# A change to a kernel

A Trainium2 kernel in raw Bass. Each change is traced through the code before it is run; then its result is given, and at the end why.

## The inputs

From the reference program:

~~~python
D_MODEL = 1024
BATCH = 1
SEQ = 512
DEPTH = 2
DEC_BATCH = 8
DEC_SEQ = 8
PAST_LEN = 256
PAGE_SIZE = 128
HEAD_DIM = 64
N_MOBA_HEADS = 4
N_SWA_HEADS = 4
SWA_GROUPS = ((128, 1), (512, 4), (2048, 16))
N_SWA_GROUPS = len(SWA_GROUPS)
N_ATTN_HEADS = N_MOBA_HEADS + N_SWA_GROUPS * N_SWA_HEADS
ATTN_IN = 3 * N_ATTN_HEADS * HEAD_DIM
ATTN_OUT = (N_MOBA_HEADS + N_SWA_HEADS) * HEAD_DIM
MOBA_BLOCK = 256
MOBA_TOPK = 3
Q_BLOCK = 128
ROPE_THETA = 10000.0
GLA_HEADS = 4
GLA_DK = D_MODEL // 2 // GLA_HEADS
GLA_DV = D_MODEL // GLA_HEADS
GLA_RANK = 16
GLA_TAU = 16.0
GLA_CHUNK = 64
GLA_IN = 2 * GLA_HEADS * GLA_DK + 2 * GLA_HEADS * GLA_DV
D_FF = 2816
CONV_W = 3
N_EVEN = (DEPTH + 1) // 2
N_ODD = DEPTH // 2
DN_ALPHA = (2.0 * DEPTH) ** 0.25
DN_BETA = (8.0 * DEPTH) ** -0.25
LN_EPS = 1e-5
RMS_EPS = 1e-6
kernel_name = "moba_dilated_gla_convffn_deepnorm_step"
~~~

The reference program's inputs, by name, type and shape:

~~~text
x_prompt: float32 [1, 512, 1024]
x_sample: float32 [8, 8, 1024]
cache_moba_kv: float32 [1, 20, 128, 2, 4, 64]
state_swa0_kv: float32 [1, 8, 128, 2, 4, 64]
state_swa1_kv: float32 [1, 8, 256, 2, 4, 64]
state_swa2_kv: float32 [1, 8, 256, 2, 4, 64]
state_gla: float32 [1, 8, 4, 128, 256]
state_ffn_conv: float32 [2, 8, 2, 5632]
page_table: int32 [8, 2]
attn_w_in: float32 [1, 1024, 3072]
attn_w_out: float32 [1, 512, 1024]
gla_w_in: float32 [1, 1024, 3072]
gla_w_a1: float32 [1, 1024, 16]
gla_w_a2: float32 [1, 16, 512]
gla_b_a: float32 [1, 512]
gla_norm_g: float32 [1, 256]
gla_w_out: float32 [1, 1024, 1024]
ln_mix_g: float32 [2, 1024]
ln_mix_b: float32 [2, 1024]
ffn_w_up: float32 [2, 1024, 5632]
ffn_conv_w: float32 [2, 3, 5632]
ffn_conv_b: float32 [2, 5632]
ffn_w_down: float32 [2, 2816, 1024]
ln_ffn_g: float32 [2, 1024]
ln_ffn_b: float32 [2, 1024]
~~~

## The kernel

This version passes the check below. Parts that the changes do not touch are left out, as marked.

~~~python
from contextlib import ExitStack
import concourse.bass as bass
from concourse import mybir
F32 = mybir.dt.float32
F32R = mybir.dt.float32r
I32 = mybir.dt.int32
U8 = mybir.dt.uint8
ALU = mybir.AluOpType
ACT = mybir.ActivationFunctionType
AXX = mybir.AxisListType.X
P = 128
D = 1024
KD = D // P
NP = 512
SEQS, T_NEW = 8, 8
NS = SEQS * T_NEW
NT = NP + NS
TILES = [(0, P), (P, P), (2 * P, P), (3 * P, P), (NP, NS)]
NTILE = len(TILES)
PQ = NP // P
HALF = 512
SPLIT = NT // 2
PRE = NP - SPLIT
HD = 64
# ... lines 25 to 28 left out
SIDE = 2 * SEQS + 4
UP_RUNS = [(1, 0), (0, 0), (1, 1), (0, 1)]
TAIL = 2 + 2 * SEQS
# ... lines 32 to 35 left out
GH, GK, GV = 4, 128, 256
NLEV = 7
# ... lines 38 to 43 left out
NBLK = 7
# ... lines 45 to 49 left out
UNIT = 2048
UNITS = ([("attn_in", c, NTILE) for c in range(12)] + [("attn_out", c, NTILE) for c in range(2)]
# ... lines 52 to 55 left out
UNIT_NO = {(k, c): n for n, (k, c, _) in enumerate(UNITS)}
STEPS_BEFORE = [sum(s for _, _, s in UNITS[:n]) for n in range(len(UNITS) + 1)]
# ... lines 58 to 86 left out
def decayed_of(m):
    h, l = divmod(m, NLEV + 1)
    return None if l == NLEV else h * NLEV + l
LEVEL_STEPS = GH * (NLEV + 1)
# ... lines 91 to 99 left out
class Count:
    def __init__(self, sem):
        self.sem, self.n = sem, 0
    def one(self):
        self.n += 1
        return 1
def build_program(nc, io):
    with ExitStack() as ctx:
        def sb(name, shape, dt=F32):
            return ctx.enter_context(nc.sbuf_tensor(name, shape, dt))
        def sem(name):
            return ctx.enter_context(nc.semaphore(name))
        SBUF_FIRST = 16512
        def at_place(name, shape, first, dt=F32):
            return nc.alloc_sbuf_tensor_at(name, shape, dt, offset=SBUF_FIRST + 4 * first)
# ... lines 115 to 120 left out
        w_lo = at_place("w_lo", [P, 2, UNIT], 23552, F32R)
        ident = at_place("ident", [P, P], 27648)
        ln_stats = at_place("ln_stats", [P, NTILE, 2, 6], 27776)
        ln_mv = at_place("ln_mv", [P, NTILE, 2], 27840)
        ln_sd = at_place("ln_sd", [P, NTILE, 2], 27856)
        eps_ln = at_place("eps_ln", [P, 2], 27872)
        page_ids = at_place("page_ids", [1, 16], 27880, I32)
        arena = at_place("arena", [P, 24592], 27904)
# ... lines 129 to 135 stand in the diff
        xTh = xh_reg[:, :].rearrange("p (k n) -> p k n", k=KD)
        xTl = xl_reg[:, :].rearrange("p (k n) -> p k n", k=KD)
        def cut(region, at, n):
            return region[:, at:at + n]
# ... lines 140 to 152 stand in the diff
        small = cut(arena, 19712, 216)
        mx = small[:, 0:64].rearrange("p (n g) -> p n g", g=4)
# ... lines 155 to 184 left out
        g_v = cut(arena, 0, 5120).rearrange("p (t c) -> p t c", t=NTILE)
        g_r = cut(arena, 5120, 5120).rearrange("p (t c) -> p t c", t=NTILE)
        g_q = cut(arena, 10240, GH * NT).rearrange("p (h n) -> p h n", h=GH)
# ... lines 188 to 191 left out
        att = [cut(arena, at, NT) for at in (18304, 18880, 20064, 20640)]
        from_start = [lev_e[:, i] for i in range(2)]
# ... lines 194 to 200 left out
        g_rs = g_small[:, 20:40].rearrange("p (t h) -> p t h", t=NTILE)
        g_ba = g_small[:, 40:44]
        g_norm = cut(arena, 19776, GV)
# ... lines 204 to 209 left out
        g_qb = pair_of(0, NT)
# ... lines 211 to 213 left out
        g_qz = [x[:, 0:SEQS * NS].rearrange("p (s n) -> p s n", s=SEQS) for x in qz_places]
        g_qz_own = [x.rearrange("p (s n) -> p s n", s=SEQS)[:, :, 0:T_NEW] for x in qz_places]
        g_kz = [x.rearrange("p (s n) -> p s n", s=SEQS) for x in pair_of(4736, SEQS * P)]
        g_state = pair_of(6784, GV)
        g_sst = [x.rearrange("p (s n) -> p s n", s=SEQS)
                 for x in (cut(gla_side, 7296, SEQS * GV), cut(arena, 21560, SEQS * GV))]
        squares = cut(gla_side, 9344, GV)
        gb_of = [gb, gb, cut(arena, 10240, 2 * D).rearrange("p (a c) -> p a c", a=2), gb]
        x_loaded = [sem(f"x_loaded{t}") for t in range(NTILE)]
# ... lines 223 to 232 left out
        steps = sem("steps")
        turned = sem("turned")
        turned_out = sem("turned_out")
        vec = sem("vec")
# ... lines 237 to 253 left out
        sc_done = sem("sc_done")
        so_scaled = sem("so_scaled")
# ... lines 256 to 262 stand in the diff
        ln_root = sem("ln_root")
        ln_done = sem("ln_done")
# ... lines 265 to 276 left out
        s_state_out = [sem(f"s_state_out{i}") for i in range(2)]
        decays = sem("decays")
# ... lines 279 to 281 left out
        gates = sem("gates")
# ... lines 283 to 285 left out
        lev_zero = sem("lev_zero")
        lev_diff = sem("lev_diff")
        lev_exp = sem("lev_exp")
        lev_ready = sem("lev_ready")
# ... lines 290 to 292 left out
        go_done = sem("go_done")
        gs_done = sem("gs_done")
        sq_done = sem("sq_done")
        go_read = sem("go_read")
        gs_read = sem("gs_read")
        y_ready = sem("y_ready")
# ... lines 299 to 306 left out
        BATCH_BEFORE_SAMPLE = UP0 + 4 * sum(P_BATCH) + PQ
# ... lines 308 to 312 left out
        BATCH_O = [UP0 + 4 * sum(P_BATCH[:qi + 1]) + qi for qi in range(PQ)]
        LO_BATCHES = ([b for b in range(TURNS_X)] + BATCH_O
# ... lines 315 to 320 stand in the diff
        block = ctx.enter_context(nc.Block())
        def unit_source(n):
            kind, c, _ = UNITS[n]
            if kind in ("attn_in", "gla_vr", "gla_out"):
                w = {"attn_in": io["attn_w_in"], "gla_vr": io["gla_w_in"], "gla_out": io["gla_w_out"]}[kind][0]
# ... lines 326 to 335 left out
            src = w[k0 * P:(k0 + kn) * P, c0:c0 + cn].rearrange("(k p) c -> p k c", p=P)
            dst = raw[:, n % 2, 0:unit_width(n)].rearrange("p (k c) -> p k c", k=kn)[:, :, 0:cn]
            return [(dst[:, a:a + kn // 2, :], src[:, a:a + kn // 2, :]) for a in (0, kn // 2)]
# ... lines 339 to 341 left out
        def _(sp):
            def load_unit(n):
                if n >= 2:
# ... lines 345 to 354 stand in the diff
            sp.dma_start(page_ids[:, :], io["page_table"].rearrange("s (g o) -> o (s g)", o=1)).then_inc(pages_loaded, 16)
            for n in range(2, 14):
                load_unit(n)
            sp.wait_ge(turned, TURNS_X)
            sp.dma_start(s_mask, io["sample_masks"][:, 0, :]).then_inc(smask_loaded, 16)
            sp.wait_ge(pages_loaded, 16)
            def cache_rows(s, what):
                def to(b, n):
                    return k_stage[s % 2][:, b:b + n, :] if what == 0 else values_of[s][:, b:b + n, :]
                done = k_cached[s % 2] if what == 0 else v_cached[s // 4]
                if what == 0 and s >= 2:
                    sp.wait_ge(turned, keys_turned(s - 2))
                for pg in range(2):
                    page = sp.value_load(page_ids[0:1, 2 * s + pg:2 * s + pg + 1], min_val=0,
                                         max_val=io["cache_moba_kv"].shape[1] - 1)
                    src = io["cache_moba_kv"][0, bass.ds(page, 1), :, what].rearrange("o r h d -> r o (h d)")
                    sp.dma_start(to(pg, 1), src).then_inc(done, 16)
                for g in range(3):
                    src = io[f"state_swa{g}_kv"][0, s, :, what].rearrange("(b r) h d -> r b (h d)", r=P)
                    sp.dma_start(to(CACHE_BLOCK[g + 1], GROUP_PAST[g + 1] // P), src).then_inc(done, 16)
            for s in range(2):
                cache_rows(s, 0)
            sp.wait_ge(steps, STEPS_BEFORE[12])
            for s in range(4):
                cache_rows(s, 1)
            for g in range(3):
                rows = io[f"state_swa{g}_kv"].shape[2]
                sp.dma_start(io[f"swa{g}_s"][0, :, 0:rows - T_NEW].rearrange("s r a h d -> s (r a h d)"),
                             io[f"state_swa{g}_kv"][0, :, T_NEW:rows].rearrange("s r a h d -> s (r a h d)")).then_inc(kv_stored, 16)
            for s in range(2, SEQS):
                cache_rows(s, 0)
                if s in (4, 5):
                    sp.wait_ge(turned, BATCH_O[PQ - 1] + 1)
                    cache_rows(s, 1)
            sp.wait_ge(s_read, 16 * 4 + 4)
            sp.dma_start(s_mask, io["sample_masks"][:, 1, :]).then_inc(smask_loaded, 16)
# ... lines 391 to 399 stand in the diff
                                 .rearrange("q o c -> q (o c)")).then_inc(gb_loaded, 16)
            def ffn_up(l):
                for a, (r0, rn, src) in enumerate((
                        (0, 2 * SEQS, io["state_ffn_conv"][l].rearrange("s r c -> (s r) c")),
                        (2 * SEQS, 3, io["ffn_conv_w"][l]),
                        (2 * SEQS + 3, 1, io["ffn_conv_b"][l:l + 1, :]))):
                    sp.dma_start(side[r0:r0 + rn, :], src).then_inc(side_loaded, 16)
                base = UNIT_NO[(f"up{l}", 0)]
                with sp.Fori(0, NJ // 2) as i:
                    for u in range(2):
                        sp.wait_ge(lo_done, i * 2 + (base + u - 1))
                        slot = (base + u) % 2
                        place = raw[:, slot, :].rearrange("p (v k c) -> p v k c", v=2, k=KD)
                        for v in range(2):
                            src = (io["ffn_w_up"][l].rearrange("(k p) c -> p k c", p=P)
                                   [:, :, bass.ds((i * 2 + u) * P + v * DFF, P)])
                            sp.dma_start(place[:, v, :, :], src).then_inc(raw_loaded[slot], 16)
# ... lines 417 to 458 left out
        def _(pe):
# ... lines 460 to 569 left out
            def sample_values(tile):
# ... lines 571 to 579 left out
                for merged in range(2):
# ... lines 581 to 583 left out
                    for i in mine:
# ... lines 585 to 589 left out
                        for s4 in range(4):
                            rows = slice(32 * s4, 32 * s4 + 32)
                            mm = pe.matmul(ps[rows, 4, cols], pT[:, i, rows], values_of[4 * tile + s4][:, cb, :], start=False,
# ... lines 593 to 597 left out
                for j in range(4):
                    mm = pe.transpose(ps[:, 7, j * P:(j + 1) * P], o_tok[:, j * P:(j + 1) * P], ident[:, :])
                mm.then_inc(so_turned, 1)
            turn_keys(0)
            pe.wait_ge(qz_ready, 1)
            for s in range(SEQS):
# ... lines 604 to 606 left out
                pe.wait_ge(turned_out, keys_turned(s))
                if s4 == 0:
                    pe.wait_ge(s_read, 64 + 4 * tile)
                for g in range(4):
                    rows = slice(32 * s4, 32 * s4 + 32)
                    past = GROUP_PAST[g]
                    for pair in range(2):
                        b = pair * NBLK + CACHE_BLOCK[g]
                        pe.matmul(ps[rows, g, 0:past], qz[:, 2 * g + pair, s].rearrange("p h q -> p (h q)"),
                                  kcT[s % 2][:, b:b + past // P, :].rearrange("p b c -> p (b c)"),
                                  start=pair == 0, stop=pair == 1, tile_position=(0, 32 * s4))
                    for pair in range(2):
                        mm = pe.matmul(ps[rows, g, past:past + NS], qz[:, 2 * g + pair, s].rearrange("p h q -> p (h q)"),
                                       qkT[:, 8 + 2 * g + pair, NP:NT],
                                       start=pair == 0, stop=pair == 1, tile_position=(0, 32 * s4))
# ... lines 622 to 628 stand in the diff
                for v in range(2):
                    turn([(j * SIDE, side[0:SIDE, (v * NJ + j) * P:(v * NJ + j + 1) * P]) for j in range(NJ)])
            def products_before_norm(stage, groups, before_tile=None):
                sums = norm_sums(stage)
                for c, t in norm_steps(stage):
                    n = NORM_UNITS[stage][c]
                    half, g = divmod(c, len(groups(0)))
                    k0, kn = groups(c)[g]
                    unit_here(n)
                    if stage % 2 == 0 and (c, t) == norm_steps(stage)[-5]:
                        turn_sides(stage // 2)
                    if before_tile is not None:
                        before_tile(c, t)
# ... lines 642 to 648 stand in the diff
                    turn_x(t)
            def run_here(m, stage, first_batch):
# ... lines 651 to 659 left out
            def ffn(l):
# ... lines 661 to 673 left out
                def turn_tail(j, u, first):
# ... lines 675 to 677 left out
                    for v in range(2):
                        mm = pe.transpose(ps[0:TAIL, TURN[u], v * P:v * P + P], tl[:, u, v, :], ident[:, :])
# ... lines 680 to 734 left out
            def level_products(m):
# ... lines 736 to 742 left out
                for c in range(PQ):
                    mm = pe.matmul(ps[:, TURN[m % 2], c * P:(c + 1) * P], kk[:, c * P:(c + 1) * P], qq[:, c * P:(c + 1) * P],
                                   start=True, stop=True)
                mm.then_inc(lev_prod, 1)
                if LEV_WITH_SAMPLE[l]:
                    if m:
                        pe.wait_ge(lev_read, levels_done(m - 1))
                    pe.matmul(ps[0:NS, 7, 0:NS], kk[:, NP:NT], qq[:, NP:NT], start=True, stop=True).then_inc(lev_prod, 1)
            for i in range(8):
# ... lines 752 to 754 left out
                for t in range(NTILE):
# ... lines 756 to 759 left out
                    if 0 <= m < LEVEL_STEPS:
# ... lines 761 to 763 left out
            def turn_keys_of(h):
                pe.wait_ge(kz_ready, 3 * h + 1)
                turn([(c * P, g_kb[h % 2][:, c * P:(c + 1) * P]) for c in range(PQ)])
# ... lines 767 to 775 stand in the diff
                pe.wait_ge(turned_out, BATCH_GLA + 2 * h + 2)
                for c in range(PQ):
# ... lines 778 to 802 stand in the diff
                        turn_keys_of(h + 1)
                    state_product(h, PQ + s, g_kz[par][0:NS, s, :], vv)
            def turn_y(t):
                r0, n = TILES[t]
                pe.wait_ge(y_ready, t + 1)
                for half in range(2):
                    turn([(j * P, g_r[0:n, t, (half * 4 + j) * P:(half * 4 + j + 1) * P]) for j in range(4)])
# ... lines 810 to 821 left out
        def _(act):
            batch = Count(turned_out)
            def take(dst, src_view, wait_more=None):
                act.wait_ge(turned, batch.n + 1)
# ... lines 826 to 831 left out
            def split_hi(n):
                act.wait_ge(raw_loaded[n % 2], 16 * LOADS * (n // 2 + 1))
                if n >= 2:
                    act.wait_ge(steps, freed(n - 2))
                a = unit_width(n)
                act.activation(w_hi[:, n % 2, 0:a], raw[:, n % 2, 0:a], ACT.Copy).then_inc(hi_done, 1)
# ... lines 838 to 886 left out
            def sample_probs(tile):
# ... lines 888 to 892 left out
                if tile:
                    act.wait_ge(spv_done, tile)
                for b0 in range(0, len(KEY_BLOCKS), 4):
                    blocks = KEY_BLOCKS[b0:b0 + 4]
                    full = [b[1] for b in blocks]
                    act.wait_ge(turned, batch.n + 1)
                    bank = TURN[batch.n % 2]
                    for j, kn in enumerate(full):
                        ins = act.activation(pT[0:kn, b0 + j, :], ps[0:kn, bank, j * P:(j + 1) * P], ACT.Copy)
                    ins.then_inc(turned_out, batch.one())
            take_keys(0)
            for s in range(SEQS):
                if s + 1 < SEQS:
# ... lines 906 to 913 stand in the diff
                    n = TILES[t][1]
                    act.wait_ge(ln_var, stage * NTILE + t + 1)
# ... lines 916 to 918 left out
                    if t == 3 and stage < 3:
                        split_hi(NORM_UNITS[stage][-1] + 1)
# ... lines 921 to 928 left out
            def ffn(l):
# ... lines 930 to 932 left out
                def copy_up(j, u, first):
                    slot = (base + u + 1) % 2
                    act.wait_ge(raw_loaded[slot], (j - u) * 16 + 32 * ((base + u + 1) // 2 + 1))
                    act.wait_ge(steps, j * 4 + STEPS_BEFORE[base])
# ... lines 937 to 1013 left out
            for run in range(2):
                ins = act.activation(g_t1[0:16, run * SPLIT:(run + 1) * SPLIT], ps[0:16, (4, 7)[run], 0:SPLIT], ACT.Copy)
            ins.then_inc(fm_read, 1)
# ... lines 1017 to 1021 left out
            act.activation(g_tmp, zz, ACT.Abs).then_inc(gates, 1)
            act.wait_ge(gates, 1)
            act.activation(g_tmp, g_tmp, ACT.Exp, scale=-1.0).then_inc(gates, 1)
            act.wait_ge(gates, 2)
            act.activation(g_tmp, g_tmp, ACT.Ln, bias=1.0).then_inc(gates, 1)
            def decay(m):
                g = decayed_of(m) if m < LEVEL_STEPS else None
                if g is not None:
                    act.wait_ge(lev_diff, g + 1)
                    e = lev_e[:, g % 2, 0:NT if g % NLEV < 3 else NP]
                    act.activation(e, e, ACT.Exp, scale=1.0 / TAU).then_inc(lev_exp, 1)
            for i in range(8):
                c, late = divmod(i, 2)
                for t in range(NTILE):
# ... lines 1036 to 1043 stand in the diff
                    act.wait_ge(steps, steps_at("gla_vr", i, t))
                    dst = (g_v if c < 2 else g_r)[0:n, t, (c % 2) * HALF:(c % 2 + 1) * HALF]
                    act.activation(dst, ps[0:n, t, :], ACT.Copy).then_inc(tok_read, 1)
            split_hi(UNIT_NO[("gla_out", 1)])
            sq = Count(sq_done)
            def decays_of(h):
                if h == 0:
                    act.wait_ge(lev_ready, GH * NLEV)
                elif h >= 2:
                    act.wait_ge(gs_read, (h - 1) * HEAD_STEPS)
                act.activation(from_start[h % 2], g_b[:, h], ACT.Exp, scale=1.0 / TAU).then_inc(decays, 1)
                act.wait_ge(end_diff, h + 1)
                act.activation(to_end, to_end, ACT.Exp, scale=1.0 / TAU).then_inc(decays, 1)
            def take_keys_of(h):
                if h >= 2:
                    act.wait_ge(gs_done, (h - 1) * HEAD_STEPS)
# ... lines 1060 to 1064 left out
            for t in range(NTILE):
                n = TILES[t][1]
                act.activation(g_r[0:n, t, :], g_r[0:n, t, :], ACT.Silu).then_inc(r_gate, 1)
            for h in range(GH):
                for t in range(NTILE):
                    if t == 3 and h + 1 < GH:
                        decays_of(h + 1)
                    n = TILES[t][1]
# ... lines 1073 to 1079 stand in the diff
            act.wait_ge(sq_done, GH * NTILE)
            act.activation(g_rs.rearrange("p t h -> p (t h)"), g_ss.rearrange("p t h -> p (t h)"), ACT.Sqrt,
# ... lines 1082 to 1088 stand in the diff
                split_hi(UNIT_NO[("gla_out", c)] + 1)
            ln_roots(2)
# ... lines 1091 to 1093 left out
        def _(dve):
            vs = Count(vec)
            def settle():
                dve.wait_ge(vec, vs.n)
            dve.memset(eps_ln[:, 0:1], LN_EPS)
            dve.memset(eps_ln[:, 1:2], RMS_EPS).then_inc(vec, vs.one())
            def split_lo(n):
                dve.wait_ge(hi_done, n + 1)
                a = unit_width(n)
                dve.tensor_tensor(w_lo[:, n % 2, 0:a], raw[:, n % 2, 0:a], w_hi[:, n % 2, 0:a].bitcast(F32),
                                  ALU.subtract).then_inc(lo_done, 1)
# ... lines 1105 to 1184 left out
            for tile in range(2):
# ... lines 1186 to 1201 left out
                dve.reciprocal(srd[:, tile, :], sden[:, tile, :]).then_inc(vec, vs.one())
                settle()
                dve.wait_ge(spv_done, tile + 1)
                if tile == 0:
                    dve.wait_ge(turned, BATCH_O[PQ - 1] + 1)
                for merged in range(2):
                    cols = slice(256 * merged, 256 * merged + 256)
                    dve.tensor_scalar(o_tok[:, cols], ps[:, 4, cols], srd[:, tile, merged:merged + 1], None,
                                      ALU.mult).then_inc(so_scaled, 1)
                dve.wait_ge(so_turned, tile + 1)
                for part in range(2):
                    for merged in range(2):
                        for pair in range(2):
                            for b in range(2):
                                src = (ps[HD * b:HD * b + HD, 7, (2 * merged + pair) * P:(2 * merged + pair + 1) * P]
                                       .rearrange("p (s h q) -> p s h q", s=4, h=4)[:, :, 2 * pair + b, :])
                                t0 = NP + 32 * tile
                                hi, lo = [x[HD * b:HD * b + HD, 2 * merged + pair, t0:t0 + 32].rearrange("p (s q) -> p s q", s=4)
                                          for x in (xTh, xTl)]
                                ins = (dve.tensor_tensor(lo, src, hi.bitcast(F32), ALU.subtract) if part
                                       else dve.tensor_copy(hi, src))
                    if part == 0:
# ... lines 1224 to 1233 stand in the diff
                dve.bn_stats(ln_stats[0:n, t, half, :], z).then_inc(vec, vs.one())
            def normalise(stage, t):
                n = TILES[t][1]
                settle()
                dve.bn_aggr(ln_mv[0:n, t, :], ln_stats[0:n, t, :, :]).then_inc(ln_var, 1)
                dve.wait_ge(ln_var, stage * NTILE + t + 1)
                x = x_tok[0:n, t, :]
                dve.scalar_tensor_tensor(x, x, ln_mv[0:n, t, 0:1], gb_of[stage][0:n, 0, :], ALU.subtract, ALU.mult).then_inc(vec, vs.one())
                dve.wait_ge(ln_root, stage * NTILE + t + 1)
                dve.reciprocal(ln_sd[0:n, t, 1:2], ln_sd[0:n, t, 0:1]).then_inc(vec, vs.one())
                settle()
                dve.scalar_tensor_tensor(x, x, ln_sd[0:n, t, 1:2], gb_of[stage][0:n, 1, :], ALU.mult, ALU.add).then_inc(ln_done, 1)
            def residual_ln(stage, duty, first_batch):
# ... lines 1247 to 1250 left out
                for i, (c, t) in enumerate(norm_steps(stage)):
                    if t == 0 and c < len(units) - 1:
                        duty(c)
                    half, late = divmod(c, per_half)
# ... lines 1255 to 1283 left out
            def conv(j, u, l, first, amid=None):
# ... lines 1285 to 1289 left out
                for v in (1, 0):
# ... lines 1291 to 1294 left out
                    for tap in range(3):
# ... lines 1296 to 1300 left out
                        for y, e in ((yp, ep), (ys, es)):
                            if tap == 0:
                                ins = dve.tensor_scalar(y, e, w, fj[:, u, v, SIDE - 1:SIDE], ALU.mult, ALU.add)
                            else:
                                ins = dve.scalar_tensor_tensor(y, e, w, y, ALU.mult, ALU.add)
                            ins.then_inc(conv_step, 1)
                if not first:
                    dve.wait_ge(tail_turned, j + (l * NJ - 1))
                for v in range(2):
                    dve.tensor_copy(tl[:, u, v, 0:2], ext[:, u, v, 512:514])
                    ins = dve.tensor_copy(tl[:, u, v, 2:TAIL].rearrange("p (s r) -> p s r", r=2), ext_s[:, u, v, :, 8:10])
                ins.then_inc(tail_ready, 1)
                dve.wait_ge(conv_step, base + 12)
                dve.wait_ge(silu_done, j + (l * NJ + 1))
                dve.tensor_tensor(hT[:, bass.ds(j, 1), :].rearrange("p o n -> p (o n)"), conv_y[:, u, 0, :],
                                  conv_y[:, u, 1, :], ALU.mult).then_inc(conv_step, 1)
            def ffn(l):
                conv(0, 0, l, True)
                conv(1, 1, l, True)
                with dve.Fori(1, NJ // 2 - 1) as i:
                    conv(i * 2, 0, l, False)
# ... lines 1322 to 1328 stand in the diff
            down_norm(0, BATCH_LN1)
            for n in units_of("gla_qk", 4) + [UNIT_NO[("gla_a1", 0)]]:
                split_lo(n + 1)
            dve.memset(g_ss, 0.0).then_inc(vec, vs.one())
            dve.wait_ge(gla_loaded, 96)
            dve.tensor_copy(g_mask, mask_words).then_inc(vec, vs.one())
            dve.wait_ge(gates, 3)
# ... lines 1336 to 1339 left out
            for h in range(GH):
                ins = dve.tensor_tensor_scan(g_b[:, h], g_reset, g_b[:, h], 0.0, ALU.mult, ALU.add)
            ins.then_inc(scanned, 1)
# ... lines 1343 to 1346 left out
            def differences(m):
                g = decayed_of(m) if m < LEVEL_STEPS else None
                if g is None:
                    return
                h, l = divmod(g, NLEV)
                half = 1 << l
                ncol = NT if l < 3 else NP
                if g >= 2:
                    dve.wait_ge(lev_ready, g - 1)
                b, d = blocks(g_b[:, h], ncol, half), blocks(lev_e[:, g % 2], ncol, half)
                ref = b[:, :, 0, half - 1:half].to_broadcast([P, ncol // (2 * half), half])
                dve.tensor_tensor(d[:, :, 1, :], b[:, :, 1, :], ref, ALU.subtract)
                dve.tensor_tensor(d[:, :, 0, :], ref, b[:, :, 0, :], ALU.subtract).then_inc(lev_diff, 1)
            def decayed(m):
                g = decayed_of(m)
                if g is None:
                    return
                h, l = divmod(g, NLEV)
                half = 1 << l
                ncol = NT if l < 3 else NP
                dve.wait_ge(lev_exp, g + 1)
                if g == 0:
                    dve.wait_ge(lev_zero, 2)
                if g >= 2:
                    before = [n for n in range(m) if decayed_of(n) == g - 2][0]
                    dve.wait_ge(lev_prod, levels_done(before))
                e = blocks(lev_e[:, g % 2], ncol, half)
                q, k = blocks(g_q[:, h], ncol, half), blocks(g_k[:, h], ncol, half)
                dve.tensor_tensor(blocks(lev_q[:, g % 2], ncol, half)[:, :, 1, :], q[:, :, 1, :], e[:, :, 1, :], ALU.mult)
                dve.tensor_tensor(blocks(lev_k[:, g % 2], ncol, half)[:, :, 0, :], k[:, :, 0, :], e[:, :, 0, :],
                                  ALU.mult).then_inc(lev_ready, 1)
            def placed(m):
# ... lines 1379 to 1383 left out
                else:
                    dve.wait_ge(lev_zero, 6)
                a = att[h]
                mask = g_mask[:, l:l + 1, :].to_broadcast([P, PQ, P])
                dve.copy_predicated(a[:, 0:NP].rearrange("p (c n) -> p c n", c=PQ), mask,
                                    ps[:, TURN[m % 2], :].rearrange("p (c n) -> p c n", c=PQ)).then_inc(lev_read, 1)
                if LEV_WITH_SAMPLE[l]:
                    dve.wait_ge(lev_prod, n + 2)
# ... lines 1392 to 1397 stand in the diff
                        split_lo(UNIT_NO[("gla_vr", i)] + 1)
# ... lines 1399 to 1411 stand in the diff
                par = h % 2
                if h:
                    dve.wait_ge(kz_ready, 3 * h - 2)
                for a, b, n, c in ((0, NP, PQ, P), (NP, NT, SEQS, T_NEW)):
                    bb = g_b[:, h, a:b].rearrange("p (n c) -> p n c", n=n)
# ... lines 1417 to 1430 stand in the diff
                if h >= 2:
                    dve.wait_ge(gs_done, (h - 1) * HEAD_STEPS)
                dve.wait_ge(turned_out, BATCH_GLA + 2 * h + 2)
                dve.tensor_tensor(g_kz[par][0:NS, :, :], g_kt[par][0:NS, PQ:PQ + 1, :].to_broadcast([NS, SEQS, P]),
                                  seq_of_row.rearrange("p (s o) -> p s o", o=1).to_broadcast([NS, SEQS, P]), ALU.mult).then_inc(kz_ready, 1)
            def gate_out(h, t):
                n = h * NTILE + t
                rows = TILES[t][1]
                dve.wait_ge(sq_done, n + 1)
# ... lines 1440 to 1450 stand in the diff
                if c >= 2:
                    dve.wait_ge(go_done, h * NTILE + c)
                if c == 1 and h:
                    dve.wait_ge(p_state_out, 16 * h)
# ... lines 1455 to 1464 stand in the diff
                for c in range(PQ):
                    bring_state(h, c)
# ... lines 1467 to 1469 left out
                    prepare(h + 1)
                gate_out(h, 3)
# ... lines 1472 to 1502 stand in the diff
        def _(pool):
            pool.dma_start(ident[:, :], io["ident"]).then_inc(consts_loaded, 16)
            def zero_pads():
                for x in (xTh, xTl):
                    pool.memset(x[:, :, NT:SLOT].bitcast(F32), 0.0).then_inc(pad_zero, 1)
# ... lines 1508 to 1535 left out
            for c in range(8):
                for b in range(2):
                    src = qkT[HD * b:HD * b + HD, c, NP:NT].rearrange("p (s q) -> p s q", s=SEQS)
                    ins = pool.tensor_copy(qz[HD * b:HD * b + HD, c, :, 2 * (c % 2) + b, :], src)
            ins.then_inc(qz_ready, 1)
# ... lines 1541 to 1550 left out
            pool.wait_ge(soT_ready, 2)
            pool.wait_ge(steps, STEPS_BEFORE[14])
# ... lines 1553 to 1555 left out
            for z in (lev_q, lev_k):
                pool.memset(z, 0.0).then_inc(lev_zero, 1)
# ... lines 1558 to 1563 stand in the diff
                pool.wait_ge(gs_read, (h + 1) * HEAD_STEPS)
# ... lines 1565 to 1572 stand in the diff
                n = TILES[t][1]
                pool.wait_ge(ln_done, 3 * NTILE + t + 1)
                dst = (io["y_prompt"][0, t * P:(t + 1) * P, :] if t < PQ
                       else io["y_sample"].rearrange("s t c -> (s t) c"))
                pool.dma_start(dst, x_tok[0:n, t, :]).then_inc(y_stored, 16)
# ... lines 1578 to 1580 left out
            for i in range(2):
                pool.wait_ge(s_state_out[i], 32)
# ... lines 1583 to 1597 left out
def shape_constants():
    import numpy as np
    past_len, theta, off = 256, 10000.0, -1.0e30
    half = HD // 2
# ... lines 1602 to 1639 left out
def kernel(**inputs):
# ... lines 1641 to 1644 left out
    arrays, io = {}, {}
    given = {name: np.ascontiguousarray(inputs[name]) for name in _INS}
    for name, a in list(given.items()) + list(shape_constants().items()):
        arrays[f"in_{name}"] = a
        io[name] = nc.dram_tensor(f"in_{name}", a.shape, mybir.dt.from_np(a.dtype), kind="ExternalInput").ap()
    for name, shape in _OUTS:
        io[name] = nc.dram_tensor(f"out_{name}", shape, F32, kind="ExternalOutput").ap()
# ... lines 1652 to 1654 left out
~~~

## The check

Each version is built for the chip and then run in the instruction-level simulator with its race detector on. The run must end, and the outputs must be finite and agree with the reference within bounds. A version can fail by a data race, a semaphore race, a deadlock, NaN or inf, wrong values, a read of memory that it has not written, or a refusal by the build. The simulator fills memory that was never written with NaN and refuses most reads of bytes that still belong to an earlier tile. The race detector takes semaphore waits and drains, with what follows from them, as order. Queue order serves between TensorE's matmuls and transposes, except in the row-tile case below; on another engine it does not order a compute instruction's write after an earlier compute instruction's read, whatever the distance. It also counts as data races, when nothing orders them, two engines on one PSUM bank and 32-partition quadrant, reads included; two matmuls from different row tiles of one tiling mode into one bank and quadrant; and two Pool instructions in which different Q7 cores both read or both write the same 16 partitions, the cores being counted from each operand's start partition. A wait on an engine's compute instruction covers its earlier compute instructions. Most reads of SBUF or PSUM bytes last written under another tensor's name are refused, padding included.

## Change 1, to the kernel above

~~~diff
--- before.py
+++ after.py
@@ -129,7 +129,7 @@
         attn_side = at_place("attn_side", [P, 4 * SLOT], 5120 + 4 * SLOT)
         attn_side2 = at_place("attn_side2", [P, 4 * SLOT], 10240 + 4 * SLOT)
         gla_side = at_place("gla_side", [P, 2 * KD * SLOT], 5120)
-        v_cache_reg = at_place("v_cache_reg", [P, 4 * NBLK * 256], 19456)
+        v_cache_reg = at_place("v_cache_reg", [P, 4, UNIT], 19456)
         ps = ctx.enter_context(nc.psum_tensor("ps", [P, 8, HALF], F32))
         TURN = (5, 6)
         x_tok = x_reg[:, :].rearrange("p (t c) -> p t c", t=NTILE)
@@ -140,13 +140,13 @@
         gb = cut(arena, 21560, 2 * D).rearrange("p (a c) -> p a c", a=2)
         v_tok = cut(arena, 0, 5120).rearrange("p (t c) -> p t c", t=NTILE)
         qkT = cut(arena, 5120, 16 * NT).rearrange("p (c n) -> p c n", c=16)
-        v_cache = v_cache_reg[:, :].rearrange("p (s b c) -> p s b c", s=4, b=NBLK)
         masks = cut(arena, 14336, 1792)
         MASK_AT = [0, 512, 768, 1280]
         s_buf = cut(arena, 16128, 3584).rearrange("p (b c) -> p b c", b=2)
-        values_of = [v_cache[:, s % 4] for s in range(SEQS)]
-        for s_, region_ in ((4, masks), (5, cut(arena, 16128 + 1792, 1792))):
-            values_of[s_] = region_.rearrange("p (b c) -> p b c", b=NBLK)
+        values_of = [region.rearrange("p (b c) -> p b c", b=NBLK) for region in
+                     [v_cache_reg[:, i, 0:NBLK * 256] for i in range(4)]
+                     + [masks, cut(arena, 16128 + 1792, 1792)]
+                     + [v_cache_reg[:, i, 0:NBLK * 256] for i in (1, 3)]]
         def score_at(qi, g):
             width = (qi + 1) * P
             return [0, 512, 512 + min(width, 256), 512 + min(width, 256) + width][g]
@@ -256,7 +256,7 @@
         spv_done = sem("spv_done")
         so_turned = sem("so_turned")
         soT_ready = sem("soT_ready")
-        x_again = sem("x_again")
+        x_again = [sem(f"x_again{t}") for t in range(NTILE)]
         gb_loaded = sem("gb_loaded")
         z_read = sem("z_read")
         ln_var = sem("ln_var")
@@ -315,6 +315,10 @@
                       + [b0 + b for b0 in (BATCH_LN0, BATCH_LN1, BATCH_Y, BATCH_LN2) for b in range(TURNS_X)])
         def keys_turned(s):
             return BATCH_BEFORE_SAMPLE + (s + 1) * K_BATCH + (SP_BATCH if s > 5 else 0)
+        def state_place(n):
+            return ps[:, n % 3, 0:GV]
+        def head_out_place(n, rows):
+            return ps[0:rows, (3, 4, 7)[n % 3], 0:GV]
         def h_count(l, c, t):
             before = l * (2 * len(DOWN_GROUPS) + NTILE - 1)
             return before + (t + 1 if c == 0 else c + NTILE)
@@ -345,10 +349,12 @@
                     sp.wait_ge(lo_done, n - 1)
                 for dst, src in unit_source(n):
                     sp.dma_start(dst, src).then_inc(raw_loaded[n % 2], 16)
-            for t in range(NTILE):
+            def load_x(t, done):
                 n = TILES[t][1]
                 src = io["x_prompt"][0, t * P:(t + 1) * P, :] if t < PQ else io["x_sample"].rearrange("s t c -> (s t) c")
-                sp.dma_start(x_tok[0:n, t, :], src).then_inc(x_loaded[t], 16)
+                sp.dma_start(x_tok[0:n, t, :], src).then_inc(done[t], 16)
+            for t in range(NTILE):
+                load_x(t, x_loaded)
                 if t == 1:
                     load_unit(0)
             load_unit(1)
@@ -391,9 +397,11 @@
             sp.wait_ge(spv_done, 1)
             for s in range(6, SEQS):
                 cache_rows(s, 1)
+            sp.wait_ge(turned, keys_turned(6))
+            load_x(0, x_again)
             sp.wait_ge(spv_done, 2)
-            sp.dma_start(x_tok[:, 0:PQ, :], io["x_prompt"][0].rearrange("(t p) c -> p t c", p=P)).then_inc(x_again, 16)
-            sp.dma_start(x_tok[0:NS, PQ, :], io["x_sample"].rearrange("s t c -> (s t) c")).then_inc(x_again, 16)
+            for t in range(1, NTILE):
+                load_x(t, x_again)
             def load_ln(n, which, l):
                 for a, v in enumerate((io[f"ln_{which}_g"], io[f"ln_{which}_b"])):
                     sp.dma_start(gb_of[n][:, a, :], v[l:l + 1, :].partition_broadcast(P)
@@ -622,7 +630,6 @@
                 mm.then_inc(sc_done, 1)
                 if s in (4, 7):
                     sample_values(s // 7)
-            pe.wait_ge(soT_ready, 2)
             lo_here(BATCH_O[PQ - 1], 1)
             def turn_sides(l):
                 pe.wait_ge(side_loaded, 48 * (l + 1))
@@ -642,7 +649,10 @@
                     if half == 1 and g == 0:
                         pe.wait_ge(z_read, 2 * stage * NTILE + sums.index((0, t)) + 1)
                     project(n, t, k0, kn, g == 0, g == len(groups(0)) - 1)
-            products_before_norm(0, lambda c: [(0, 4)])
+            def samples_here(c, t):
+                if t == PQ:
+                    pe.wait_ge(soT_ready, 2)
+            products_before_norm(0, lambda c: [(0, 4)], samples_here)
             def after_ln(stage, tiles):
                 for t in tiles:
                     pe.wait_ge(ln_done, stage * NTILE + t + 1)
@@ -767,9 +777,9 @@
                 turn([(0, g_kb[h % 2][:, NP:NT])])
             def state_product(h, i, lhs, rhs):
                 n = h * HEAD_STEPS + i
-                if n >= 4:
-                    pe.wait_ge(gs_read, n - 3)
-                pe.matmul(ps[:, n % 4, 0:GV], lhs, rhs, start=True, stop=True).then_inc(gs_done, 1)
+                if n >= 3:
+                    pe.wait_ge(gs_read, n - 2)
+                pe.matmul(state_place(n), lhs, rhs, start=True, stop=True).then_inc(gs_done, 1)
             turn_keys_of(0)
             for h in range(GH):
                 par = h % 2
@@ -778,25 +788,25 @@
                     state_product(h, c, g_kt[par][:, c, :], g_v[:, c, h * GV:(h + 1) * GV])
                 for c in range(PQ):
                     n = h * NTILE + c
-                    if n >= 2:
-                        pe.wait_ge(go_read, n - 1)
-                    bank = (4, 7)[n % 2]
-                    mm = pe.matmul(ps[:, bank, 0:GV], att[h][:, c * P:(c + 1) * P], g_v[:, c, h * GV:(h + 1) * GV],
+                    if n >= 3:
+                        pe.wait_ge(go_read, n - 2)
+                    place = head_out_place(n, P)
+                    mm = pe.matmul(place, att[h][:, c * P:(c + 1) * P], g_v[:, c, h * GV:(h + 1) * GV],
                                    start=True, stop=c == 0)
                     if c >= 1:
                         pe.wait_ge(gs_read, h * HEAD_STEPS + c)
-                        mm = pe.matmul(ps[:, bank, 0:GV], g_qb[par][:, c * P:(c + 1) * P], g_state[(c - 1) % 2],
+                        mm = pe.matmul(place, g_qb[par][:, c * P:(c + 1) * P], g_state[(c - 1) % 2],
                                        start=False, stop=True)
                     mm.then_inc(go_done, 1)
                 n = h * NTILE + PQ
-                pe.wait_ge(go_read, n - 1)
-                bank = (4, 7)[n % 2]
+                pe.wait_ge(go_read, n - 2)
+                place = head_out_place(n, NS)
                 vv = g_v[0:NS, PQ, h * GV:(h + 1) * GV]
                 pe.wait_ge(kz_ready, 3 * h + 3)
                 pe.wait_ge(gla_state_in[par], 16 * (h // 2 + 1))
-                pe.matmul(ps[0:NS, bank, 0:GV], att[h][0:NS, NP:NT], vv, start=True, stop=False)
+                pe.matmul(place, att[h][0:NS, NP:NT], vv, start=True, stop=False)
                 for s in range(SEQS):
-                    mm = pe.matmul(ps[0:NS, bank, 0:GV], g_qz[par][:, s, :], g_sst[par][:, s, :], start=False, stop=s == SEQS - 1)
+                    mm = pe.matmul(place, g_qz[par][:, s, :], g_sst[par][:, s, :], start=False, stop=s == SEQS - 1)
                 mm.then_inc(go_done, 1)
                 for s in range(SEQS):
                     if s == 4 and h + 1 < GH:
@@ -906,8 +916,10 @@
                     take_keys(s + 1)
                 if s in (4, 7):
                     sample_probs(s // 7)
+                if s == 5:
+                    act.wait_ge(spv_done, 1)
+                    split_hi(12)
             act.wait_ge(spv_done, 2)
-            split_hi(12)
             split_hi(13)
             def ln_roots(stage):
                 for t in range(NTILE):
@@ -1036,8 +1048,8 @@
                     if t == 0:
                         split_hi(UNIT_NO[("gla_vr", i)] + 1)
                     m = i * NTILE + t - LEV_FIRST
-                    if m + 1 >= 0:
-                        decay(m + 1)
+                    if m + 2 >= 0:
+                        decay(m + 2)
                     if not late:
                         continue
                     n = TILES[t][1]
@@ -1073,7 +1085,7 @@
                     act.wait_ge(go_done, sq.n + 1)
                     if sq.n >= 1:
                         act.wait_ge(sq_done, sq.n)
-                    act.activation(squares[0:n, :], ps[0:n, (4, 7)[sq.n % 2], 0:GV], ACT.Square,
+                    act.activation(squares[0:n, :], head_out_place(sq.n, n), ACT.Square,
                                    accum_out=g_ss[0:n, t, h:h + 1]).then_inc(sq_done, sq.one())
                 if h + 1 < GH:
                     take_keys_of(h + 1)
@@ -1082,7 +1094,6 @@
                            bias=eps_ln[:, 1:2], scale=1.0 / GV).then_inc(gates, 1)
             act.wait_ge(p_state_out, 16 * GH)
             act.wait_ge(s_state_out[0], 32)
-            act.wait_ge(s_state_out[1], 32)
             for t in range(NTILE):
                 take_x(t)
             for c in range(1, 3):
@@ -1224,10 +1235,13 @@
                         ins.then_inc(vec, vs.one())
                         settle()
                 ins.then_inc(soT_ready, 1)
-            split_lo(12)
+                if tile == 0:
+                    split_lo(12)
             def residual(stage, half, t, step, count):
                 n = TILES[t][1]
                 dve.wait_ge(steps, step)
+                if count <= 2 * NTILE and half == 0:
+                    dve.wait_ge(x_again[t], 16)
                 z = x_tok[0:n, t, half * HALF:(half + 1) * HALF]
                 dve.scalar_tensor_tensor(z, z, ALPHA, ps[0:n, t, :], ALU.mult, ALU.add).then_inc(z_read, 1)
                 dve.wait_ge(z_read, count)
@@ -1322,7 +1336,6 @@
                     conv(i * 2 + 1, 1, l, False)
                 conv(NJ - 2, 0, l, False)
                 conv(NJ - 1, 1, l, False, lambda: h_split(l, 0))
-            dve.wait_ge(x_again, 32)
             residual_ln(0, lambda c: split_lo(13), BATCH_LN0)
             dve.wait_ge(v_stored, V_STORES)
             ffn(0)
@@ -1392,6 +1405,9 @@
                     dve.copy_predicated(a[0:NS, NP:NT], g_mask[0:NS, l, 0:NS], ps[0:NS, 7, 0:NS]).then_inc(lev_read, 1)
             differences(0)
             differences(1)
+            decayed(0)
+            dve.wait_ge(lev_ready, 1)
+            differences(2)
             for i in range(1, 8):
                 for t in range(NTILE):
                     if t == 0:
@@ -1399,13 +1415,11 @@
                     m = i * NTILE + t - LEV_FIRST
                     if not 0 <= m < LEVEL_STEPS:
                         continue
-                    decayed(m)
                     if m >= 1:
                         placed(m - 1)
-                    g = decayed_of(m)
-                    if g is not None:
-                        dve.wait_ge(lev_ready, g + 1)
-                    differences(m + 2)
+                    if m + 1 < LEVEL_STEPS:
+                        decayed(m + 1)
+                    differences(m + 3)
             placed(LEVEL_STEPS - 1)
             split_lo(UNIT_NO[("gla_out", 1)])
             def prepare(h):
@@ -1417,14 +1431,17 @@
                     ins = dve.tensor_tensor(to_end[:, a:b].rearrange("p (n c) -> p n c", n=n),
                                             bb[:, :, c - 1:c].to_broadcast([P, n, c]), bb, ALU.subtract)
                 ins.then_inc(end_diff, 1)
-                dve.wait_ge(decays, 2 * h + 1)
                 if h >= 2:
                     dve.wait_ge(go_done, (h - 1) * NTILE)
                     dve.wait_ge(turned, BATCH_GLA + 2 * (h - 1))
-                dve.tensor_tensor(g_qb[par], g_q[:, h], from_start[par], ALU.mult).then_inc(vec, vs.one())
+                if h == 0:
+                    dve.wait_ge(steps, STEPS_BEFORE[UNIT_NO[("gla_out", 0)]])
                 dve.wait_ge(decays, 2 * h + 2)
                 dve.tensor_tensor(g_kb[par], g_k[:, h], to_end, ALU.mult).then_inc(kz_ready, 1)
+                dve.tensor_tensor(g_qb[par], g_q[:, h], from_start[par], ALU.mult).then_inc(vec, vs.one())
                 settle()
+                if h == 0:
+                    dve.wait_ge(lev_zero, 8)
                 dve.tensor_copy(g_qz_own[par], g_qb[par][:, NP:NT].rearrange("p (s t) -> p s t", s=SEQS)).then_inc(kz_ready, 1)
             def prepare_samples(h):
                 par = h % 2
@@ -1440,11 +1457,11 @@
                 if h == 0:
                     dve.wait_ge(r_gate, t + 1)
                 r = g_r[0:rows, t, h * GV:(h + 1) * GV]
-                dve.tensor_tensor(r, ps[0:rows, (4, 7)[n % 2], 0:GV], r, ALU.mult).then_inc(go_read, 1)
+                dve.tensor_tensor(r, head_out_place(n, rows), r, ALU.mult).then_inc(go_read, 1)
             def bring_state(h, c):
                 n = h * HEAD_STEPS + c
                 dve.wait_ge(gs_done, n + 1)
-                bank = ps[:, n % 4, 0:GV]
+                bank = state_place(n)
                 if c == 0:
                     dve.tensor_copy(g_state[0], bank).then_inc(gs_read, 1)
                     return
@@ -1455,10 +1472,12 @@
                 dve.wait_ge(gs_read, n)
                 dve.scalar_tensor_tensor(g_state[c % 2], g_state[(c - 1) % 2], from_start[h % 2][:, c * P + P - 1:c * P + P], bank,
                                          ALU.mult, ALU.add).then_inc(gs_read, 1)
-            dve.wait_ge(steps, STEPS_BEFORE[UNIT_NO[("gla_out", 0)]])
-            for z in g_qz:
-                dve.memset(z, 0.0).then_inc(vec, vs.one())
-            settle()
+            def normed(t):
+                n = TILES[t][1]
+                for h in range(GH):
+                    r = g_r[0:n, t, h * GV:(h + 1) * GV]
+                    ins = dve.scalar_tensor_tensor(r, r, g_rs[0:n, t, h:h + 1], g_norm[0:n, :], ALU.mult, ALU.mult)
+                ins.then_inc(y_ready, 1)
             prepare(0)
             prepare_samples(0)
             for h in range(GH):
@@ -1472,31 +1491,30 @@
                 gate_out(h, 4)
                 for s in range(SEQS):
                     n = h * HEAD_STEPS + PQ + s
+                    if h == GH - 1 and s == 5:
+                        dve.wait_ge(gates, 4)
+                        dve.reciprocal(g_rs, g_rs).then_inc(vec, vs.one())
+                        settle()
+                        dve.wait_ge(go_read, GH * NTILE)
+                        normed(0)
+                        normed(1)
                     if s == 0:
                         dve.wait_ge(go_done, (h + 1) * NTILE)
                     dve.wait_ge(gs_done, n + 1)
                     col = NP + s * T_NEW + T_NEW - 1
                     state = g_sst[h % 2][:, s, :]
-                    dve.scalar_tensor_tensor(state, state, from_start[h % 2][:, col:col + 1], ps[:, n % 4, 0:GV],
+                    dve.scalar_tensor_tensor(state, state, from_start[h % 2][:, col:col + 1], state_place(n),
                                              ALU.mult, ALU.add).then_inc(gs_read, 1)
                 if h + 1 < GH:
                     prepare_samples(h + 1)
-            dve.wait_ge(gates, 4)
-            dve.reciprocal(g_rs, g_rs).then_inc(vec, vs.one())
-            settle()
-            dve.wait_ge(go_read, GH * NTILE)
-            for t in range(NTILE):
-                n = TILES[t][1]
-                for h in range(GH):
-                    r = g_r[0:n, t, h * GV:(h + 1) * GV]
-                    ins = dve.scalar_tensor_tensor(r, r, g_rs[0:n, t, h:h + 1], g_norm[0:n, :], ALU.mult, ALU.mult)
-                ins.then_inc(y_ready, 1)
+            for t in range(2, NTILE):
+                normed(t)
             dve.wait_ge(p_state_out, 16 * GH)
             dve.wait_ge(s_state_out[0], 32)
-            dve.wait_ge(s_state_out[1], 32)
             for t in range(NTILE):
                 x_los(BATCH_Y, t)
             residual_ln(2, lambda c: split_lo(UNIT_NO[("gla_out", c)] + 1) if c else None, BATCH_LN2)
+            dve.wait_ge(s_state_out[1], 32)
             ffn(1)
             down_norm(1, None)
         @block.gpsimd
@@ -1558,6 +1576,9 @@
             pool.wait_ge(scanned, 2)
             for z in att:
                 pool.memset(z, 0.0).then_inc(lev_zero, 1)
+            pool.wait_ge(steps, STEPS_BEFORE[UNIT_NO[("gla_out", 0)]])
+            for z in g_qz:
+                pool.memset(z, 0.0).then_inc(lev_zero, 1)
             for h in range(GH):
                 pool.wait_ge(gs_read, h * HEAD_STEPS + PQ)
                 pool.dma_start(io["gla_p"][0, 0, h], g_state[1]).then_inc(p_state_out, 16)
@@ -1565,8 +1586,7 @@
                 pool.dma_start(io["gla_s"][0, :, h].rearrange("s d v -> d s v"), g_sst[h % 2]).then_inc(s_state_out[h % 2], 16)
             pool.wait_ge(go_read, GH * NTILE)
             pool.wait_ge(p_state_out, 16 * GH)
-            for i in range(2):
-                pool.wait_ge(s_state_out[i], 32)
+            pool.wait_ge(s_state_out[0], 32)
             zero_pads()
             ffn(1)
             for t in range(NTILE):
~~~

### Trace

1. The hunks in order.
- `v_cache_reg` becomes `[P, 4, UNIT]` at word 19456.
- `values_of`: 0–3 in slots 0–3, 4 and 5 unchanged, 6 and 7 in slots 1 and 3 (before: 2 and 3).
- `x_again` becomes one semaphore per tile.
- `state_place(n)`: banks `n % 3`; `head_out_place(n)`: banks `(3, 4, 7)[n % 3]`.
- `load_x` helper.
- Tile 0 of x reloads after `turned >= keys_turned(6)`, tiles 1–4 after `spv_done >= 2`.
- PE: `soT_ready >= 2` moves to the step `t == PQ` (two hunks).
- PE: `state_product` and head outputs get three-deep waits.
- ACT: `split_hi(12)` moves to `s == 5`; `decay(m + 2)`; Square reads `head_out_place`; `s_state_out[1]` wait removed.
- DVE: `split_lo(12)` after tile 0; `residual` waits `x_again[t]`; old wait removed.
- DVE: level loop runs one step further ahead.
- DVE `prepare`: reordered, waits `steps` and `lev_zero >= 8`; new banks; `g_qz` memsets removed; `normed(0)`, `normed(1)` move into `h == 3, s == 5`; `s_state_out[1]` wait moves after `residual_ln(2)`.
- Pool: two `g_qz` memsets on `lev_zero`; `s_state_out[1]` wait dropped.

2. Layout of `v_cache_reg`. It spans words 19456 to 19456 + 8192 = 27648, where `ident` starts, so it fits exactly. `w_lo` holds 23552–27648: slots 2 and 3 are `w_lo[:, 0]` and `w_lo[:, 1]`. Slots 0 and 1 (19456–23552) have the size of a `[P, 2, UNIT]` buffer; the declarations of `w_hi` and `raw` are left out. Unit 12 uses weight slot `12 % 2 = 0`, which matches cache slots 0 and 2. After `spv_done >= 1` only cache slots 1 and 3 are reloaded, for sequences 6 and 7.

3. Does unit 12's early split overwrite live values? ACT has `act.wait_ge(spv_done, 1)` before `split_hi(12)`, so PE has finished reading values 0–3. DVE `split_lo(12)` waits `hi_done >= 13` and follows its own `spv_done >= 1`. It writes `w_lo[:, 0]` (cache slot 2), which tile 1 no longer reads. Both writes precede PE's reads under their own names. `split_hi(13)` still follows `spv_done >= 2`, and `split_lo(13)` follows it through `hi_done`. `split_hi(12)` needs unit 12 loaded (`lo_done >= 11`) and `freed(10)`, both from the projection phase, so no cycle forms.

4. Early reload of `x_tok[:, 0]`. `keys_turned(6)` counts the batches through sequence 6's key turn. SP stands after `spv_done >= 1` and the loads for 6 and 7, and PE's key turn 6 depends on none of the later SP work. The buffers that share `x_reg` in this phase (`k_stage` or others) are declared in lines left out. The wait covers everything PE read up to key turn 6, which includes `k_stage[0]`'s last use. `residual` waits `x_again[t] >= 16` when `count <= 10` and `half == 0`, that is stage 0; each semaphore receives exactly one DMA of 16. The later halves come after that wait on the same queue.

5. Moved `soT_ready` wait. Tiles 0–3 of the output projection read `xTh[:, k, 0:512]` and write banks 0–3. DVE's sample copies write columns `NP + 32*tile` onward and read bank 7, and the `tensor_scalar` steps before them read bank 4. Tile 4 writes bank 4 and waits `soT_ready >= 2`, which DVE increments after its bank-4 reads. Banks 0–3 held the scores; PE's `sample_values(1)` consumes probabilities derived from them and precedes these matmuls, its waits being in lines left out. Stage 0 has c = 0, 1, so `norm_steps(0)[-5]` is (1, 0) if c is the outer index, and `turn_sides` then comes after (0, 4) and its wait.

6. Level pipeline, with `decayed_of(m)` None at m = 7, 15, 23, 31.
- Prologue: `differences(0)`, `differences(1)`, `decayed(0)` waits `lev_exp >= 1`. ACT issues `decay(0)` at m = −2, before its `tok_read` copy of that step, waiting only `lev_diff >= 1`.
- `differences(2)` writes `lev_e[:, 0]` and waits `lev_ready >= 1`.
- m = 0: `decayed(1)`, then `differences(3)` waits `lev_ready >= 2`, which `decayed(1)` gives.
- m = 5: `decayed(6)` raises `lev_ready` to 7; `differences(8)` has g = 7 and waits 6.
- m = 6: `decayed(7)` is skipped; `differences(9)` has g = 8 and waits 7, met.
- m = 7: `decayed(8)` (g = 7) waits `lev_prod` through m = 5; `differences(10)` (g = 9) waits 8, met.
- m = 31: `differences(34)` returns at once.
Each write of `lev_e[g % 2]` waits for the reader g − 2. `decayed(m + 1)` waits products of step m − 1 or earlier, which `placed(m - 1)` has just needed. ACT at step m needs `differences(m + 2)`, issued by DVE at step m − 1, which needs `decay(m)` from ACT's step m − 2. The chain descends. The value of `LEV_FIRST` is left out; `decay(0)` needs it to be at least 2, and DVE's loop from i = 1 needs at least 5.

7. State banks. `gs_read` is incremented once per n in order (4 `bring_state`, 8 sample steps per head). Product n waits `gs_read >= n - 2`, so reader n − 3, same bank, is done. At h = 0, c = 3, it waits 1, given by `bring_state(0, 0)`, which needs only `gs_done >= 1`. At h = 1, n = 12, it waits 10: sample steps of head 0, which follow `go_done >= 5`, already issued. The last, n = 47, waits 45.

8. Head-output banks. n ≥ 3 waits `go_read >= n - 2`, which covers `gate_out(n - 3)`; that waited `sq_done`, so ACT's Square on the bank is done and ACT and DVE never read it together. n = 0 newly writes bank 3 unguarded by `go_read`. Its earlier reader is ACT's `tok_read` copy; PE waited `turned_out >= BATCH_GLA + 2`, a later ACT instruction, which covers it. For n = 3 the wait needs `gate_out(0, 0)`; the loop lines placing it are left out, and the old wait `go_read >= n - 1` was stricter.

9. `prepare`. `decays >= 2h + 2` covers both exponentials. `to_end` is rewritten after `kz_ready >= 3h - 2`, still the `g_kb` increment, as the order of `kz_ready` increments is unchanged. `lev_zero` counts 2 + 4 + 2 = 8, all from Pool in order; the copy into `g_qz_own` waits 8, covering both memsets, and parity 1 follows on the queue. Two memsets write different places with the same cores. The `steps` wait precedes the first `g_kb` write at h = 0.

10. Early `normed`. `gates >= 4` is ACT's Sqrt after `sq_done >= 20`, needing `go_done >= 20` and ACT's `gs_read >= 24` wait, all before s = 5 of head 3. `go_read >= 20` follows `gate_out(3, 4)`. `y_ready` still counts 1 to 5. `turn_y(0)` on PE comes after its last state product and uses banks 5 and 6, away from DVE's banks 0–2.

11. Removed `s_state_out[1]` waits. `g_sst[1]` lies in `arena` at 21560–23608, not in `gla_side`, which `xTh`/`xTl` overwrite; so of the two `s_state_out` semaphores `take_x`, `x_los` and `zero_pads` need only `s_state_out[0]`, beside the kept `p_state_out` waits. Stage 2 uses `gb_of[2]` at arena 10240. `gb` at 21560 is reloaded for stage 3 by SP, whose wait is left out and unchanged. DVE waits before `ffn(1)`; ACT's and Pool's FFN writes are left out. The final Pool wait on both remains.

12. Weighing. No printed line shows an unordered access, an unreachable count or an illegal operand. The riskiest new access is the early DMA into `x_tok[:, 0]`, closed by `sp.wait_ge(turned, keys_turned(6))` as far as the printed lines go; next are the FFN writes near `g_sst[1]`, held by `dve.wait_ge(s_state_out[1], 32)`. A failure, if any, would most likely be a data race there. The forecast is a pass.

Verdict before the run: it passes the check (chance of passing: 66 in 100).

### Result

The version passed the check.

## Why change 1 passed

A near version failed with a data race:

~~~text
PsumBankConflict: PSUM bank conflict (core 0): Activation READ(ps) and the earlier PE WRITE(ps) both use PSUM bank 4, partitions 0-31, and nothing orders them: the earlier instruction is PE instruction #5688 and engine Activation is only synchronized with PE instructions through #5684.
Prior Instruction I-5554 :  PE Matmult wait:S[gs_read]>=2 out=[dt.float32@ps_set+2304:[[4096, 128], [1, 256]]] in=[dt.float32@gla_side_64_set+7040:[[10240, 128], [1, 256]], dt.float32@gla_side_64_set+256:[[10240, 128], [1, 128]]] start_tensor_calc=False stop_tensor_calc=True tile_size=(128, 128) tile_position=(0, 0)  update:S[go_done]++1
[cut]
~~~

From that version to this one:

~~~diff
--- before.py
+++ after.py
@@ -317,7 +317,7 @@
             return BATCH_BEFORE_SAMPLE + (s + 1) * K_BATCH + (SP_BATCH if s > 5 else 0)
         def state_place(n):
-            return ps[:, n % 4, n // 4 % 2 * GV:n // 4 % 2 * GV + GV]
+            return ps[:, n % 3, 0:GV]
         def head_out_place(n, rows):
-            return ps[0:rows, (4, 7)[n % 2], n // 2 % 2 * GV:n // 2 % 2 * GV + GV]
+            return ps[0:rows, (3, 4, 7)[n % 3], 0:GV]
         def h_count(l, c, t):
             before = l * (2 * len(DOWN_GROUPS) + NTILE - 1)
@@ -778,6 +778,6 @@
             def state_product(h, i, lhs, rhs):
                 n = h * HEAD_STEPS + i
-                if n >= 8:
-                    pe.wait_ge(gs_read, n - 7)
+                if n >= 3:
+                    pe.wait_ge(gs_read, n - 2)
                 pe.matmul(state_place(n), lhs, rhs, start=True, stop=True).then_inc(gs_done, 1)
             turn_keys_of(0)
@@ -789,6 +789,6 @@
                 for c in range(PQ):
                     n = h * NTILE + c
-                    if n >= 4:
-                        pe.wait_ge(go_read, n - 3)
+                    if n >= 3:
+                        pe.wait_ge(go_read, n - 2)
                     place = head_out_place(n, P)
                     mm = pe.matmul(place, att[h][:, c * P:(c + 1) * P], g_v[:, c, h * GV:(h + 1) * GV],
@@ -800,5 +800,5 @@
                     mm.then_inc(go_done, 1)
                 n = h * NTILE + PQ
-                pe.wait_ge(go_read, n - 3)
+                pe.wait_ge(go_read, n - 2)
                 place = head_out_place(n, NS)
                 vv = g_v[0:NS, PQ, h * GV:(h + 1) * GV]
@@ -1492,5 +1492,5 @@
                 for s in range(SEQS):
                     n = h * HEAD_STEPS + PQ + s
-                    if h == GH - 1 and s == 4:
+                    if h == GH - 1 and s == 5:
                         dve.wait_ge(gates, 4)
                         dve.reciprocal(g_rs, g_rs).then_inc(vec, vs.one())
~~~

The easiest place to break was the changed rotation through PSUM: head outputs go from two banks to three, state products from four to three. The Trainium skill, "PSUM — Partial Sum Buffer", states that two engines on one bank and quadrant collide even at different columns, so the guard has to go by bank.

The passing version gives every live output a whole bank: `ps[0:rows, (3, 4, 7)[n % 3], 0:GV]`. From n = 3 on, output n waits `pe.wait_ge(go_read, n - 2)`, so `gate_out` of n − 3, the last user of that bank, is done; it had waited `sq_done`, which covers ACT's Square. `state_place` does the same with `n % 3` and `gs_read >= n - 2`.

The near version packed two outputs in each bank, `(4, 7)[n % 2]` with column half `n // 2 % 2 * GV`, and waited only from `n >= 4`. Output 0 and output 2 then share bank 4, at columns 0–255 and 256–511. I-5554, with `wait:S[gs_read]>=2` and `start_tensor_calc=False`, is the second matmul of h = 0, c = 2; its offset 2304 is 4 × 512 + 256. The Activation read is likely the Square of output 0, which waits `go_done >= 1` only. Its `state_place` packs banks alike; no message shows that pair. The chip is not run.

The trace in hindsight. Step 8 decided it: output n waits `go_read >= n - 2`, which frees the whole bank used by n − 3, ACT's Square included; step 7 does the same for the state banks. Steps 2, 4, 5, 6, 8 and 11 rested partly on left-out lines: the places of `w_hi` and `k_stage`, the order of `norm_steps`, `LEV_FIRST`, the position of `gate_out(0, 0)`, and the FFN writes near `g_sst[1]`. The pass settles these doubts for the simulator only. Step 12 ranked the early load of `x_tok[:, 0]` as riskiest; the near version failed in the bank rotation instead.

To carry over. When a change deepens a rotation of matmul outputs through PSUM, list the bank of each n and check that the wait before the write covers every other engine's read of that bank and quadrant. Separate columns of one bank do not count as separate slots.
